# A change to a kernel

A Trainium2 kernel in Tile. Each change is traced through the code before it is run; then its result is given, and at the end why.

## The inputs

From the reference program:

~~~python
D_MODEL = 1024
BATCH = 1
SEQ = 1024
DEPTH = 1
POOL_WINDOWS = (2, 4, 8, 16)
POOL_WIDTH = D_MODEL // 2
POOL_GROUP = POOL_WIDTH // len(POOL_WINDOWS)
N_HEADS = 8
QK_NOPE = 64
QK_ROPE = 32
QK_HEAD = QK_NOPE + QK_ROPE
V_HEAD = 64
ATTN_WIDTH = N_HEADS * V_HEAD
Q_LORA = D_MODEL // 4
KV_LORA = D_MODEL // 8
MIX_WIDTH = POOL_WIDTH + ATTN_WIDTH
IN_SPLITS = (POOL_WIDTH, POOL_WIDTH, Q_LORA, KV_LORA, QK_ROPE, ATTN_WIDTH)
IN_WIDTH = sum(IN_SPLITS)
ROPE_THETA = 10000.0
Q_BLOCK = 128
EPS = 1e-6
kernel_name = "hybrid_pool_mla_adaln_encoder_layer"
_drawn_inputs = setup_inputs
def setup_inputs(seed: int = 0) -> dict:
    key = jax.random.key(seed)
    ks = jax.random.split(key, 20)
    L, D = DEPTH, D_MODEL
    nrm = lambda k, shape, fan: jax.random.normal(k, shape, jnp.float32) * fan ** -0.5
    gain = lambda k, shape: 1.0 + 0.05 * jax.random.normal(k, shape, jnp.float32)
    return {
        "x": jax.random.normal(ks[0], (BATCH, SEQ, D), jnp.float32),
        "c": jax.random.normal(ks[1], (BATCH, D), jnp.float32),
        "positions": jnp.tile(jnp.arange(SEQ, dtype=jnp.int32)[None, :], (BATCH, 1)),
        "ada_w": nrm(ks[2], (L, D, 3 * D), D) * 0.5,
        "ada_b": 0.02 * jax.random.normal(ks[3], (L, 3 * D), jnp.float32),
        "norm_g": gain(ks[4], (L, D)),
        "w_in": nrm(ks[5], (L, D, IN_WIDTH), D),
        "pool_w": nrm(ks[6], (L, len(POOL_WINDOWS), POOL_GROUP, POOL_GROUP), POOL_GROUP),
        "pool_scale": gain(ks[7], (L, POOL_WIDTH)),
        "g_q_lat": gain(ks[8], (L, Q_LORA)),
        "w_uq": nrm(ks[9], (L, Q_LORA, N_HEADS * QK_HEAD), Q_LORA),
        "g_kv_lat": gain(ks[10], (L, KV_LORA)),
        "w_ukv": nrm(ks[11], (L, KV_LORA, N_HEADS * (QK_NOPE + V_HEAD)), KV_LORA),
        "g_qnorm": gain(ks[12], (L, QK_HEAD)),
        "g_knorm": gain(ks[13], (L, QK_HEAD)),
        "w_out": nrm(ks[14], (L, MIX_WIDTH, D), MIX_WIDTH),
    }
def setup_inputs(seed=0):
    import zlib
    import numpy as np
    out = dict(_drawn_inputs(seed))
    spreads = {}
    factors = {'ada_b': 5.407,
     'norm_g': 5.913,
     'pool_scale': 8.0,
     'g_q_lat': 8.0,
     'w_uq': 4.902,
     'g_kv_lat': 8.0,
     'g_qnorm': 8.0,
     'g_knorm': 8.0}
    for name, (base, spread) in spreads.items():
        noise = np.random.default_rng([zlib.crc32(name.encode()), seed]).standard_normal(out[name].shape)
        drawn = base * np.exp(spread * noise) if base else spread * noise
        out[name] = __import__('jax').numpy.asarray(drawn.astype(out[name].dtype))
    for name, factor in factors.items():
        out[name] = (out[name] * factor).astype(out[name].dtype)
    return out
~~~

## The kernel

This version passes the check below. Parts that the changes do not touch are left out, as marked.

~~~python
from contextlib import ExitStack
import concourse.bass as bass
import concourse.tile as tile
from concourse import mybir
from concourse._compat import with_exitstack
from concourse.masks import make_identity
F32 = mybir.dt.float32
F32R = mybir.dt.float32r
F16 = mybir.dt.float16
I32 = mybir.dt.int32
AF = mybir.ActivationFunctionType
ALU = mybir.AluOpType
AX = mybir.AxisListType
PSUM = bass.MemoryType.PSUM
P = 128
S = 1024
D = 1024
NK = 8
H = 8
LAT = 416
HD = 96
HW = 97
VW = 130
EPS = 1e-6
WINDOWS = (2, 4, 8, 16)
MAGIC = 12582912.0
TWO_PI_PARTS = (6.28125, 0.001934051513671875, 1.255422830581665e-06, 2.430839973754928e-10)
INV_2PI = 0.15915494309189535
GC = 384
XH = 5
XS = (0, 1)
YX = (1, 2)
SMK = 0
SQ = 512
TBK = 4
YS = (7, 8, 9)
GTG = ("xl5", "xh6", "xl6", "xh7")
Y67 = (("xh0", "xl0"), ("xh2", "xl2"))
RT = ("xh4", "xl4", "xh5", "xh3")
LN2 = 0.6931471805599453
SM_AB, SM_NG, SM_GL, SM_PS, SM_INV, SM_EDGE, SM_N = 0, 24, 32, 35, 39, 55, 119
@with_exitstack
def body(ctx, tc, small, cond, xT, ada_sc, ada_sh, ada_gt, w_lat, w_fm, pool_w, w_uq, w_ukv, gains, pos, w_out, out):
    nc = tc.nc
    V, A, G, T, SY = nc.vector, nc.scalar, nc.gpsimd, nc.tensor, nc.sync
    def f32(ap):
        return ap.bitcast(F32)
    cp = ctx.enter_context(tc.tile_pool(name="const", bufs=1))
    wp = ctx.enter_context(tc.tile_pool(name="wring", bufs=2))
    xp = ctx.enter_context(tc.tile_pool(name="xsplit", bufs=1))
    def const(shape, name, dt=F32):
        return cp.tile(shape, dt, tag=name, name=name)
    sm = const([P, SM_N], "small")
    adab_s = sm[:, SM_AB:SM_AB + 24]
    ng_s = sm[:, SM_NG:SM_NG + 8]
# ... lines 56 to 58 left out
    edge_s = sm[:, SM_EDGE:SM_EDGE + 64]
    ident = const([P, P], "ident")
    make_identity(nc, ident)
    identr = const([P, P], "identr", F32R)
    V.tensor_copy(identr, ident)
    ones = const([P, P], "ones")
    V.memset(ones, 1.0)
    ebias = const([P, 1], "ebias")
    V.memset(ebias, 6.0 * LN2)
    ab1 = const([P, NK], "ab1")
    a_col = const([P, NK], "a_col")
    shift = const([P, NK], "shift")
    gate = const([P, NK], "gate")
    rstd = const([P, NK], "rstd")
    rb = const([P, S], "rb")
    bias_fm = const([P, 12], "bias_fm")
    vsc = const([P, 1], "vsc")
    ksc = const([P, 1], "ksc")
    esc = const([P, 1], "esc")
    xh = [xp.tile([P, S], F32R, tag=f"xh{k}", name=f"xh{k}") for k in range(NK)]
    xl = [xp.tile([P, S], F32R, tag=f"xl{k}", name=f"xl{k}") for k in range(NK)]
    def mod_col(dst, w, cb):
        V.scalar_tensor_tensor(w, w, 1.0, cb, ALU.mult, ALU.mult, accum_out=dst)
    def rsqrt0(y, v):
        V.tensor_scalar(y.bitcast(I32), v.bitcast(I32), 1, None, ALU.logical_shift_right)
        V.tensor_scalar(y.bitcast(I32), y.bitcast(I32), -1.0, 1597463007.0, ALU.mult, ALU.add)
    def rsqrt_(tmp, dst, ssq, n, d):
        v, t = tmp[:, 0, :n], tmp[:, 1, :n]
        V.tensor_scalar(v, ssq, 1.0 / d, EPS, ALU.mult, ALU.add)
        rsqrt0(dst, v)
        for _ in range(3):
            V.tensor_tensor(t, dst, dst, ALU.mult)
            V.scalar_tensor_tensor(t, t, -0.5, v, ALU.mult, ALU.mult)
            V.scalar_tensor_tensor(dst, t, 1.5, dst, ALU.add, ALU.mult)
    pre = ctx.enter_context(ExitStack())
    bank = pre.enter_context(tc.tile_pool(name="psB", bufs=7, space=PSUM))
    smallp = pre.enter_context(tc.tile_pool(name="psC", bufs=1, space=PSUM))
    def bk(name):
        return bank.tile([P, 512], F32, tag="b", name=name)
    def sbk(name):
        return smallp.tile([P, 512], F32, tag="sm", name=name)
    fm_ps = {}
    def fm_weights(i):
        raw = wp.tile([P, NK, P], F32, tag="raw", name=f"fraw{i}")
        SY.dma_start(raw, w_fm[i])
        hi = wp.tile([P, NK, P], F32R, tag="whi", name=f"whi{i}")
        lo = wp.tile([P, NK, P], F32R, tag="wlo", name=f"wlo{i}")
        for k in range(NK):
            ak = a_col[:, k:k + 1]
            A.activation(hi[:, k, :], raw[:, k, :], AF.Copy, scale=ak)
            V.scalar_tensor_tensor(lo[:, k, :], raw[:, k, :], ak, f32(hi[:, k, :]), ALU.mult, ALU.subtract)
        return raw, hi, lo
    def fm_bias(i, pb):
        G.tensor_tensor(pb, pb, shift.unsqueeze(2).broadcast_to([P, NK, P]), ALU.mult)
        for n in (4, 2, 1):
            G.tensor_tensor(pb[:, :n], pb[:, :n], pb[:, n:2 * n], ALU.add)
        psb = sbk(f"psb{i}")
        T.matmul(psb[:, 0:1], pb[:, 0, :], ones[:, 0:1], start=True, stop=True)
        V.tensor_copy(bias_fm[:, i:i + 1], psb[:, 0:1])
    def fm_mm(i, hi, lo, k0=0, k1=NK):
        if k0 == 0:
            fm_ps[i] = [bk(f"fps{i}_{n}") for n in range(2)]
        ps = fm_ps[i]
        for k in range(k0, k1):
            for j, (w, x_) in enumerate(((hi, xh), (hi, xl), (lo, xh))):
                for n in range(2):
                    T.matmul(ps[n], w[:, k, :], x_[k][:, n * 512:(n + 1) * 512],
                             start=(k == 0 and j == 0), stop=(k == NK - 1 and j == 2))
        return ps
    fm_w = {}
    def fm_tile(i):
        if i not in fm_w:
            fm_w[i] = fm_weights(i)
        raw, hi, lo = fm_w.pop(i)
        if i + 1 < 12:
            fm_w[i + 1] = fm_weights(i + 1)
        ps = fm_mm(i, hi, lo)
        fm_bias(i, raw)
        return ps
    tab = ctx.enter_context(ExitStack())
    tb = tab.enter_context(tc.tile_pool(name="tab", bufs=1, side="right"))
    TA = tb.tile([P, NK, 32], F32, tag="TA", name="TA")
    TB = tb.tile([P, NK, 32], F32, tag="TB", name="TB")
    krr = tb.tile([P, NK, 32], F32, tag="krr", name="krr")
    rqk = tb.tile([P, 2, NK, H], F32, tag="rqk", name="rqk")
    up = ctx.enter_context(ExitStack())
    mp = up.enter_context(tc.tile_pool(name="mid", bufs=1, side="right"))
    lat = mp.tile([P, NK, LAT], F32, tag="lat", name="lat")
    rlat = mp.tile([P, 2, NK], F32, tag="rlat", name="rlat")
    gn = rb[:, 704:896].rearrange("p (i c) -> p i c", i=2)
    ggk = mp.tile([P, 64], F32, tag="ggk", name="ggk")
    gqr, gkr = gn[:, 0, 64:], gn[:, 1, 64:]
    KA = krr
    KB = mp.tile([P, NK, 32], F32, tag="KB", name="KB")
    pos_i = mp.tile([P, NK], I32, tag="pos_i", name="pos_i")
    posf = mp.tile([P, NK], F32, tag="posf", name="posf")
    wu_tags = ("wuqh", "wuql", "wkvh", "wkvl")
    with ExitStack() as pa:
        ap = pa.enter_context(tc.tile_pool(name="pA", bufs=1))
        cb = ap.tile([P, D], F32, tag="cb", name="cb")
# ... lines 159 to 161 left out
        wlh = [ap.tile([P, LAT], F32R, tag=f"wlh{k}", name=f"wlh{k}") for k in range(NK)]
        wll = [ap.tile([P, LAT], F32R, tag=f"wll{k}", name=f"wll{k}") for k in range(NK)]
        wlr = [ap.tile([P, LAT], F32, tag=f"wlr{k}", name=f"wlr{k}") for k in range(NK)]
        sumsq = ap.tile([P, S], F32, tag="sumsq", name="sumsq")
        a_raw = ap.tile([P, NK], F32, tag="a_raw", name="a_raw")
        sh_raw = ap.tile([P, NK], F32, tag="sh_raw", name="sh_raw")
        NT1 = 7
        lps = [bk(f"lps{t}") for t in range(NT1)]
        def lat_mm(ps, t, k, passes=(0, 1, 2)):
            ts_ = slice(t * P, (t + 1) * P)
            for i in passes:
                l, r = ((xh, wlh), (xh, wll), (xl, wlh))[i]
                T.matmul(ps[:, :LAT], l[k][:, ts_], r[k], start=(k == 0 and i == 0),
                         stop=(k == NK - 1 and i == 2))
        ascs = []
        for k in range(NK):
            pool, tag = (wp, "raw") if k in (0, 1, 6, 7) else (mp, wu_tags[k - 2])
            ascs.append(pool.tile([P, D], F32, tag=tag, name=f"asc{k}"))
        def lat_prep(k):
            xr = ap.tile([P, S], F32, tag="xr", name=f"xr{k}", bufs=3)
# ... lines 182 to 191 left out
            G.tensor_tensor(xl[k], xr, f32(xh[k]), ALU.subtract)
            A.activation(wlh[k], wlr[k], AF.Copy, scale=a_col[:, k:k + 1])
            V.scalar_tensor_tensor(wll[k], wlr[k], a_col[:, k:k + 1], f32(wlh[k]), ALU.mult, ALU.subtract)
            return xr
        def lat_sq(k, xr):
            if k == 0:
                A.activation(sumsq, xr, AF.Square)
            else:
                sq = ap.tile([P, S], F32, tag="sq", name=f"sq{k}", bufs=2)
                A.activation(sq, xr, AF.Square)
                for eng, c_ in ((V, slice(0, SQ)), (G, slice(SQ, S))):
                    eng.tensor_tensor(sumsq[:, c_], sumsq[:, c_], sq[:, c_], ALU.add)
        def small_loads():
            SY.dma_start(gn, gains)
            SY.dma_start(pos_i, pos)
        def tables():
            V.tensor_tensor(ggk, gn[:, 0, 0:64], gn[:, 1, 0:64], ALU.mult)
            gm = rb[:, 512:704].rearrange("p (i c) -> p i c", i=3)
            p2 = ap.tile([P, 4], F32, tag="p2", name="p2")
            for i, g_ in enumerate((ggk, gqr, gkr)):
                n = g_.shape[1]
                V.scalar_tensor_tensor(gm[:, i, :n], g_, -1.0, g_, ALU.mult, ALU.max)
                V.tensor_reduce(p2[:, i:i + 1], gm[:, i, :n], AX.X, ALU.max)
            V.tensor_scalar(p2[:, 0:3], p2[:, 0:3], 1e-15, 1e15, ALU.max, ALU.min)
            V.tensor_scalar(p2[:, 0:3].bitcast(I32), p2[:, 0:3].bitcast(I32), 0x7F800000, None, ALU.bitwise_and)
            V.tensor_tensor(p2[:, 3:4], p2[:, 1:2], p2[:, 2:3], ALU.mult)
            V.tensor_tensor(p2[:, 3:4], p2[:, 3:4], p2[:, 0:1], ALU.max)
            V.tensor_scalar(esc, p2[:, 3:4], 1.0 / 1024.0, None, ALU.mult)
            V.reciprocal(ksc, p2[:, 3:4])
            V.tensor_scalar(ksc, ksc, 8.0, None, ALU.mult)
            V.tensor_scalar(gkr, gkr, p2[:, 1:2], None, ALU.mult)
            V.reciprocal(p2[:, 1:2], p2[:, 1:2])
            V.tensor_scalar(gqr, gqr, p2[:, 1:2], None, ALU.mult)
            ang, kk, sn, cs = (rb[:, j * P:j * P + P].rearrange("p (t c) -> p t c", t=NK) for j in range(4))
            V.tensor_copy(posf, pos_i)
            V.tensor_tensor(ang, posf.unsqueeze(2).broadcast_to([P, NK, 16]),
                            inv_s.unsqueeze(1).broadcast_to([P, NK, 16]), ALU.mult)
            for m in (4096.0, 1.0):
                V.tensor_scalar(kk, ang, INV_2PI / m, MAGIC, ALU.mult, ALU.add)
                V.tensor_scalar(kk, kk, MAGIC, None, ALU.subtract)
                for part in TWO_PI_PARTS:
                    V.scalar_tensor_tensor(ang, kk, -part * m, ang, ALU.mult, ALU.add)
            V.tensor_scalar(ang, ang, 3.1415925, -3.1415925, ALU.min, ALU.max)
            V.scalar_tensor_tensor(kk, ang, -1.0, ang, ALU.mult, ALU.max)
            V.tensor_scalar(kk, kk, -1.0, 1.5707963267948966, ALU.mult, ALU.add)
            A.activation(sn, ang, AF.Sin)
            A.activation(cs, kk, AF.Sin)
            for ta, tb_, g in ((TA, TB, gqr), (KA, KB, gkr)):
                for hf in range(2):
                    c_ = slice(hf * 16, hf * 16 + 16)
                    gb = g[:, c_].unsqueeze(1).broadcast_to([P, NK, 16])
                    V.tensor_tensor(ta[:, :, c_], cs, gb, ALU.mult)
                    V.tensor_tensor(tb_[:, :, c_], sn, gb, ALU.mult)
        xrs = {0: lat_prep(0)}
        for k in range(NK):
# ... lines 247 to 262 left out
        rsqrt_(ap.tile([P, 2, NK], F32, tag="rx", name="rx"), rstd, pst[:, :NK], NK, D)
# ... lines 264 to 267 left out
        for d in range(NK):
            if d < 4:
                ash = mp.tile([P, D], F32, tag=wu_tags[d], name=f"ash{d}")
            elif d < 7:
                ash = ap.tile([P, D], F32, tag="xr", name=f"ash{d}", bufs=3)
            else:
                ash = ap.tile([P, D], F32, tag="sq", name=f"ash{d}", bufs=2)
# ... lines 275 to 279 left out
        for t in range(NK):
            dg = ap.tile([P, P], F32, tag="dg", name=f"dg{t}", bufs=3)
# ... lines 282 to 289 left out
        lacc = ap.tile([P, LAT], F32, tag="lacc", name="lacc")
# ... lines 291 to 300 left out
        for t in range(NK):
            V.scalar_tensor_tensor(lat[:, t, :], lat[:, t, :], rstd[:, t:t + 1], lbias, ALU.mult, ALU.add)
            for j, (c0, c1) in enumerate(((0, 256), (256, 384))):
                jk = ap.tile([P, 256], F32, tag="ljk", name=f"ljk{t}{j}", bufs=2)
                A.activation(jk[:, :c1 - c0], lat[:, t, c0:c1], AF.Square, accum_out=lssq[:, j, t:t + 1])
        wuqh = mp.tile([P, 2, 768], F32R, tag="wuqh", name="wuqh")
        wuql = mp.tile([P, 2, 768], F32R, tag="wuql", name="wuql")
        wkvh = mp.tile([P, 1024], F32R, tag="wkvh", name="wkvh")
        wkvl = mp.tile([P, 1024], F32R, tag="wkvl", name="wkvl")
        for k in range(2):
            uqr = ap.tile([P, 768], F32, tag="xr", name=f"uqr{k}", bufs=3)
# ... lines 312 to 315 left out
        ukr = ap.tile([P, 1024], F32, tag="xr", name="ukr", bufs=3)
        SY.dma_start(ukr, w_ukv)
        A.activation(wkvh, ukr, AF.Copy, scale=glat_s[:, 2:3])
        V.scalar_tensor_tensor(wkvl, ukr, glat_s[:, 2:3], f32(wkvh), ALU.mult, ALU.subtract)
        rsqrt_(cp.tile([P, 2, NK], F32, tag="rq", name="rq"), rlat[:, 0, :], lssq[:, 0, :], NK, 256)
        rsqrt_(cp.tile([P, 2, NK], F32, tag="rk", name="rk"), rlat[:, 1, :], lssq[:, 1, :], NK, 128)
        sqv = ap.tile([P, 512], F32, tag="sq", name="sqv", bufs=2)
        A.activation(sqv, ukr[:, 512:], AF.Square, scale=glat_s[:, 2:3])
        pv = sbk("pv")
        T.matmul(pv, ones, sqv, start=True, stop=True)
# ... lines 326 to 333 left out
    qp = ctx.enter_context(tc.tile_pool(name="qkv", bufs=1, reuse_waits="tile"))
    QT = qp.tile([P, NK, H, HD], F32, tag="QT", name="QT")
    KT = qp.tile([P, NK, H, HD], F32, tag="KT", name="KT")
    VT = qp.tile([P, NK, H, VW], F16, tag="VT", name="VT")
    G.memset(VT[:, :, :, 64:65], 1.0)
    yp = [qp.tile([P, S], F32, tag="yp0", name="yp0")]
    upl = up.enter_context(tc.tile_pool(name="pU", bufs=1, side="right"))
    ssq = upl.tile([P, 2, NK, H], F32, tag="ssq", name="ssq")
    kr2 = upl.tile([P, NK], F32, tag="kr2", name="kr2")
    rkv = upl.tile([P, NK], F32, tag="rkv", name="rkv")
    V.tensor_scalar(rkv, rlat[:, 1, :], vsc, None, ALU.mult)
    def rope_key():
        V.tensor_tensor(KA, lat[:, :, 384:416], KA, ALU.mult)
        V.tensor_tensor(KB, lat[:, :, 384:416], KB, ALU.mult)
        V.tensor_tensor(krr[:, :, 0:16], KA[:, :, 0:16], KB[:, :, 16:32], ALU.subtract)
        V.tensor_tensor(krr[:, :, 16:32], KA[:, :, 16:32], KB[:, :, 0:16], ALU.add)
    def rb_mul(dst, ps):
        for n in range(2):
            V.tensor_tensor(dst[:, n * 512:(n + 1) * 512], ps[n], rb[:, n * 512:(n + 1) * 512], ALU.mult)
    def up_tr(t):
        pt = sbk(f"pt{t}")
        for j in range(3):
            T.transpose(pt[:, j * P:(j + 1) * P], lat[:, t, j * P:(j + 1) * P], ident)
        lth = upl.tile([P, 3, P], F32R, tag="lth", name=f"lth{t}", bufs=2)
        ltl = upl.tile([P, 3, P], F32R, tag="ltl", name=f"ltl{t}", bufs=2)
        p3 = pt[:, :384].rearrange("p (j c) -> p j c", j=3)
        A.activation(lth, p3, AF.Copy)
        V.tensor_tensor(ltl, p3, f32(lth), ALU.subtract)
        return lth, ltl
    def up_tok(t, lth, ltl):
# ... lines 364 to 384 left out
        A.activation(pkv[0], pkv[0], AF.Square, scale=rk)
# ... lines 386 to 389 left out
        jk = upl.tile([P, 32], F32, tag="jk", name=f"jk{t}", bufs=2)
        A.activation(jk, lat[:, t, 384:416], AF.Square, accum_out=kr2[:, t:t + 1])
    def up_norm():
        V.tensor_tensor(ssq[:, 1], ssq[:, 1], kr2.unsqueeze(2).broadcast_to([P, NK, H]), ALU.add)
        tmp = upl.tile([P, 2, P], F32, tag="lth", name="rh", bufs=2)
        rsqrt_(tmp, rqk.rearrange("p a t h -> p (a t h)"), ssq.rearrange("p a t h -> p (a t h)"), 2 * NK * H, 96)
        V.tensor_scalar(rqk[:, 0], rqk[:, 0], 128.0 * HD ** -0.5, None, ALU.mult)
        V.tensor_scalar(rqk[:, 1], rqk[:, 1], ksc, None, ALU.mult)
    rb_mul(yp[0], fm_ps[0])
    raw, hi, lo = fm_w.pop(1)
# ... lines 400 to 406 left out
        nxt = up_tr(t + 1) if t + 1 < NK else None
        up_tok(t, *lt)
        lt = nxt
    A.activation(yp[0], yp[0], AF.Silu, bias=bias_fm[:, 0:1])
# ... lines 411 to 413 left out
    gp = ctx.enter_context(tc.tile_pool(name="gates", bufs=1, reuse_waits="tile"))
    yp += [gp.tile([P, S], F32, tag=f"yp{i}", name=f"yp{i}") for i in range(1, 4)]
    dpx = ctx.enter_context(ExitStack())
    dp = dpx.enter_context(tc.tile_pool(name="pD", bufs=1, side="right", reuse_waits="tile"))
    def pool_sums(gi, ps):
        w = WINDOWS[gi]
        u = dp.tile([P, S + 16], F32, tag="t0", name=f"u{gi}")
# ... lines 421 to 424 left out
        A.activation(uc, uc, AF.Identity, bias=bias_fm[:, 2 * gi + 1:2 * gi + 2])
        s_ = gp.tile([P, S + 16], F32, tag="gT0", name=f"s{gi}_0")
        G.tensor_tensor(s_[:, 1:S + 15], u[:, 0:S + 14], u[:, 1:S + 15], ALU.add)
        lo_, m = 1, 1
        for lev in range(gi):
            n_ = gp.tile([P, S + 16], F32, tag=f"gT{1 - lev % 2}", name=f"s{gi}_{lev + 1}")
# ... lines 431 to 439 left out
        dh = gp.tile([P, S], F32R, tag="gT2", name=f"dh{gi}")
        dl = gp.tile([P, S], F32R, tag="gT3", name=f"dl{gi}")
# ... lines 442 to 444 left out
    def pool_map(gi, dh, dl):
        pwr = dp.tile([P, P], F32, tag="pwr", name=f"pwr{gi}")
        SY.dma_start(pwr, pool_w[gi])
        pwh = dp.tile([P, P], F32R, tag="pwh", name=f"pwh{gi}")
        pwl = dp.tile([P, P], F32R, tag="pwl", name=f"pwl{gi}")
# ... lines 450 to 458 left out
    def up_tail(t):
        V.tensor_tensor(QT[:, t], QT[:, t], rqk[:, 0, t, :].unsqueeze(2).broadcast_to([P, H, HD]), ALU.mult)
        V.tensor_tensor(KT[:, t, :, 0:64], KT[:, t, :, 0:64],
                        rqk[:, 1, t, :].unsqueeze(2).broadcast_to([P, H, 64]), ALU.mult)
        V.tensor_tensor(KT[:, t, :, 64:], krr[:, t, :].unsqueeze(1).broadcast_to([P, H, 32]),
                        rqk[:, 1, t, :].unsqueeze(2).broadcast_to([P, H, 32]), ALU.mult)
        ra = dp.tile([P, H, 32], F32, tag="ra", name=f"ra{t}")
        rbt = dp.tile([P, H, 32], F32, tag="rbt", name=f"rbt{t}")
        V.tensor_tensor(ra, QT[:, t, :, 64:], TA[:, t, :].unsqueeze(1).broadcast_to([P, H, 32]), ALU.mult)
        V.tensor_tensor(rbt, QT[:, t, :, 64:], TB[:, t, :].unsqueeze(1).broadcast_to([P, H, 32]), ALU.mult)
        V.tensor_tensor(QT[:, t, :, 64:80], ra[:, :, 0:16], rbt[:, :, 16:32], ALU.subtract)
        V.tensor_tensor(QT[:, t, :, 80:96], ra[:, :, 16:32], rbt[:, :, 0:16], ALU.add)
# ... lines 471 to 477 left out
        ps = fm_tile(2 * gi + 1) if gi else fm_ps[1]
# ... lines 479 to 486 left out
    def gate_tile(i, ps):
        gT[i] = gp.tile([P, S], F32, tag=f"gT{i}", name=f"gT{i}")
        rb_mul(gT[i], ps)
        A.activation(gT[i], gT[i], AF.Silu, bias=bias_fm[:, 8 + i:9 + i])
    gate_tile(0, fm_tile(8))
    ps = fm_tile(9)
# ... lines 493 to 497 left out
    dp = dpx.enter_context(tc.tile_pool(name="pD2", bufs=1, side="right", reuse_waits="tile"))
    ep = ctx.enter_context(tc.tile_pool(name="pE", bufs=2, reuse_waits="tile"))
    qs, ks, mx = {}, {}, {}
    rs = [bk, bk]
    srcs = {}
    def src_init(b, tiles):
        srcs[b] = tiles
        for w in range(2):
            V.memset(tiles[w][:, :, :, 0:1], 0.0)
            V.memset(tiles[w][:, :, :, HW:], 0.0)
        V.memset(tiles[1][:, 0, :, 0:1], 1.0)
    def conv_hi(h, w, t0=0, t1=NK):
        V.tensor_copy(srcs[h % 2][w][:, 0, t0:t1, 1:HW], (QT, KT)[w][:, t0:t1, h, :])
    def conv_lo(h, w, eng, t0=0, t1=NK):
        s_ = srcs[h % 2][w]
        eng.tensor_tensor(s_[:, 1, t0:t1, 1:HW], (QT, KT)[w][:, t0:t1, h, :], s_[:, 0, t0:t1, 1:HW], ALU.subtract)
    def turn(h, w):
        if h == 0:
            d_ = (dp.tile([P, 2, S], F16, tag="t2", name="q0") if w == 0 else
                  dp.tile([P, 2, S], F16, tag="t3", name="k0"))
        else:
            d_ = xp.tile([P, 2, S], F16, tag=f"x{'hl'[w]}{h % 3}", name=f"{'qk'[w]}{h}")
        SY.dma_start_transpose(d_.rearrange("p a (t c) -> p (a t) c", c=P),
                               srcs[h % 2][w].rearrange("p a t c -> p (a t c)"))
        (qs, ks)[w][h] = (d_[:, 0], d_[:, 1])
    def prep_max(h, qt, n, r=None):
        if qt == 0 and n == 0:
            mx[h] = ep.tile([P, NK, 2], F32, tag="mx", name=f"mx{h}")
        ps = rs[n if r is None else r](f"rs{h}{qt}{n}")
        T.matmul(ps, qs[h][0][:HW, qt * P:(qt + 1) * P], ks[h][0][:HW, n * 512:(n + 1) * 512],
                 start=True, stop=True)
        V.tensor_reduce(mx[h][:, qt, n:n + 1], ps, AX.X, ALU.max)
    nms = {}
    def prep_nm(h, hf):
        nms[h, hf] = ep.tile([P, 4], F32R, tag="nm", name=f"nm{h}{hf}")
        V.tensor_reduce(nms[h, hf], mx[h][:, hf * 4:hf * 4 + 4, :], AX.X, ALU.max, negate=True)
    def prep_row(h, hf):
        nm = nms[h, hf]
        ps = rs[0](f"row{h}{hf}")
        for i in range(4):
            T.matmul(ps[0:1, i * P:(i + 1) * P], nm[:, i:i + 1], identr, start=True, stop=True)
        A.activation(qs[h][0][0:1, hf * 512:hf * 512 + 512], ps[0:1, :], AF.Copy)
    src_init(0, [dp.tile([P, 2, NK, P], F16, tag=f"t{w}", name=f"src0{w}") for w in range(2)])
    for w in (1, 0):
        conv_hi(0, w)
        conv_lo(0, w, V)
        turn(0, w)
    gate_tile(2, fm_tile(10))
    raw, hi, lo = fm_w.pop(11)
    for j in range(8):
        ps = fm_mm(11, hi, lo, j, j + 1)
        if j >= 2:
            prep_max(0, j - 2, 0)
            prep_max(0, j - 2, 1)
        if j == 4:
            src_init(1, [xp.tile([P, 2, NK, P], F16, tag=f"x{a}3", name=f"src1{a}") for a in "hl"])
            for w in (1, 0):
                conv_hi(1, w)
                conv_lo(1, w, G)
                turn(1, w)
        if j == 5:
            prep_nm(0, 0)
        if j == 6:
            prep_row(0, 0)
    fm_bias(11, raw)
    gT[3] = gp.tile([P, S], F32, tag="gT3", name="gT3")
    rb_mul(gT[3], ps)
    pre.close()
    ctx.enter_context(tc.manual_schedule())
    stp = ctx.enter_context(tc.tile_pool(name="psS", bufs=2, space=PSUM, reuse_waits="tile"))
    avp = ctx.enter_context(tc.tile_pool(name="psV", bufs=1, space=PSUM, reuse_waits="tile"))
    rsp = ctx.enter_context(tc.tile_pool(name="psR", bufs=1, space=PSUM, reuse_waits="tile"))
    rs[0] = lambda name: rsp.tile([P, 512], F32, tag="rx", name=name)
    rs[1] = lambda name: rsp.tile([P, 512], F32, tag="ry", name=name)
    slots = {"p": ["xh4", "xl4", "xh5"], "a": ["xl5", "xh6", "xl6", "xh7"]}
    cnt = [0]
    jobs = [(h, st_ // 4, st_ % 4) for h in range(H) for st_ in range(8)]
    stt, pfs, pas = {}, {}, {}
    def scores(i, n):
        h, hf, kp = jobs[i]
        if n == 0:
            stt[i] = stp.tile([P, 2, 512], F32, tag="st", name=f"st{h}{hf}{kp}")
        qh_, ql_ = qs[h]
        kh_, kl_ = ks[h]
        c_ = slice(hf * 512, hf * 512 + 512)
        kt = kp * 2 + n
        for a, (l, r) in enumerate(((kh_, qh_), (kh_, ql_), (kl_, qh_))):
            T.matmul(stt[i][:, n, :], l[:HW, kt * P:(kt + 1) * P], r[:HW, c_], start=(a == 0), stop=(a == 2))
    def expo(i):
        h, hf, kp = jobs[i]
        pfs[i] = xp.tile([P, 2, 512], F32, tag=slots["p"][i % 3], name=f"p{h}{hf}{kp}")
        A.activation(pfs[i], stt.pop(i), AF.Exp, bias=ebias, scale=esc)
    def p_hi(i):
        h, hf, kp = jobs[i]
        pas[i] = xp.tile([P, 2, 2, 512], F16, tag=slots["a"][i % 4], name=f"ph{h}{hf}{kp}")
        A.activation(pas[i][:, 0], pfs[i], AF.Copy)
    def p_lo(i, eng, c_):
        eng.tensor_tensor(pas[i][:, 1, :, c_], pfs[i][:, :, c_], pas[i][:, 0, :, c_], ALU.subtract)
    avt = {}
    opair = {}
    def attend(i, n):
        h, hf, kp = jobs[i]
        if kp == 0 and n == 0:
            avt[0] = avp.tile([P, 2, 512], F32, tag="av", name=f"av{h}{hf}")
        kt = kp * 2 + n
        pa_ = pas[i]
        for qt in range(4):
            o_ = avt[0][:, qt // 2, (qt % 2) * 256:(qt % 2) * 256 + 129]
            first = kt == 0 and qt % 2 == 0
            T.matmul(o_, pa_[:, 0, n, qt * P:(qt + 1) * P], VT[:, kt, h, 0:129], start=first, stop=False,
                     skip_group_check=True)
            T.matmul(o_[:, 0:65], pa_[:, 1, n, qt * P:(qt + 1) * P], VT[:, kt, h, 0:65], start=False,
                     stop=kt == NK - 1, skip_group_check=True)
    ovs = {}
    def out_copy(i):
        h, hf, kp = jobs[i]
        a4 = avt[0].rearrange("p b (i c) -> p (b i) c", i=2)
        ov = ovs[h, hf] = rb[:, hf * 512:hf * 512 + 260].rearrange("p (i c) -> p i c", i=4)
        A.activation(ov, a4[:, :, 64:129], AF.Copy)
        V.tensor_tensor(ov[:, :, 1:], a4[:, :, 0:64], ov[:, :, 1:], ALU.add)
    def out_norm(i):
        h, hf, kp = jobs[i]
        ov = ovs.pop((h, hf))
        rec = ep.tile([P, 4, 1], F32, tag="rec", name=f"rec{h}{hf}")
        V.tensor_scalar(rec, ov[:, :, 0:1], vsc, None, ALU.mult)
        V.reciprocal(rec, rec)
        if h % 2 == 0 and hf == 0:
            opair[0] = xp.tile([P, 2, 4, P], F32, tag="xl7", name=f"op{h}")
        V.tensor_tensor(opair[0][:, hf, :, (h % 2) * 64:(h % 2) * 64 + 64], ov[:, :, 1:],
                        rec.broadcast_to([P, 4, 64]), ALU.mult)
    last = []
    def out_tr(i, pt=None):
        h, hf, kp = jobs[i]
        pt = rs[0](f"yt{h}{hf}") if pt is None else pt
        for j in range(4):
            T.transpose(pt[:, j * P:(j + 1) * P], opair[0][:, hf, j, :], ident)
        c_ = slice(hf * 512, hf * 512 + 512)
        if h < H - 1:
            V.tensor_tensor(gT[h // 2][:, c_], pt, gT[h // 2][:, c_], ALU.mult)
        else:
            if hf == 0:
                last.append(dp.tile([P, S], F32, tag="t3", name="ylast"))
            V.tensor_copy(last[0][:, c_], pt)
    yh, yl = [None] * NK, [None] * NK
    yq, yk = [], []
    def y_split(k, halves=(0, 1), parts=(0, 1)):
        if not yq:
            yq.append(qp.tile([P, 6, S], F32R, tag="QT", name="yq"))
            yk.append(qp.tile([P, 6, S], F32R, tag="KT", name="yk"))
        if 0 in halves and 0 in parts and k < 6:
            t_, j = (yq, yk)[k // 3][0], 2 * (k % 3)
            yh[k], yl[k] = t_[:, j], t_[:, j + 1]
        elif 0 in halves and 0 in parts:
            yh[k] = xp.tile([P, S], F32R, tag=Y67[k - 6][0], name=f"yh{k}")
            yl[k] = xp.tile([P, S], F32R, tag=Y67[k - 6][1], name=f"yl{k}")
        y = (yp + gT)[k]
        c_ = slice(halves[0] * 512, halves[-1] * 512 + 512)
        if 0 in parts:
            A.activation(yh[k][:, c_], y[:, c_], AF.Copy)
        if 1 in parts:
            V.tensor_tensor(yl[k][:, c_], y[:, c_], f32(yh[k][:, c_]), ALU.subtract)
    ow = {}
    def out_load(d):
        raw = wp.tile([P, NK, P], F32, tag="raw", name=f"oraw{d}")
        SY.dma_start(raw, w_out[d])
        ow[d] = [raw]
    def out_split(d, halves=(0, 1), parts=(0, 1), eng=V):
        if 0 in halves and 0 in parts:
            ow[d].append(wp.tile([P, NK, P], F32R, tag="whi", name=f"ohi{d}"))
            ow[d].append(wp.tile([P, NK, P], F32R, tag="wlo", name=f"olo{d}"))
        raw, hi, lo = ow[d]
        c_ = slice(halves[0] * 4, halves[-1] * 4 + 4)
        if 0 in parts:
            A.activation(hi[:, c_], raw[:, c_], AF.Copy)
        if 1 in parts:
            eng.tensor_tensor(lo[:, c_], raw[:, c_], f32(hi[:, c_]), ALU.subtract)
    gc = {}
    def gate_cols(d):
        agt = xp.tile([P, D], F32, tag=GTG[d % 4], name=f"agt{d}")
        SY.dma_start(agt, ada_gt[d])
        gc[d] = agt
    extra = {}
    XE = G
    def at(h, step, f, *a):
        extra.setdefault((h, step), []).append((f, a))
    at(4, 0, out_load, 0)
    at(4, 0, out_load, 1)
    for n in range(2):
        for part in range(2):
            for d in range(2):
                at(XH + d, XS[part] + 4 * n, out_split, d, (n,), (part,), XE)
            at(6 + n, YX[part] + 4 - 4 * n, y_split, 0, (n,), (part,))
    xr, ps = {}, {}
    def res_load(d):
        xr[d] = xp.tile([P, S], F32, tag=RT[d % 4], name=f"xres{d}")
        SY.dma_start(xr[d], xT[d])
    def new(d):
        if d % 3:
            t_ = stp.tile([P, 2, 512], F32, tag="st", name=f"ops{d}")
            ps[d] = [t_[:, 0], t_[:, 1]]
        else:
            ps[d] = [rs[n](f"ops{d}_{n}") for n in range(2)]
    def fill(d, k0, k1, ns=(0, 1)):
        hi, lo = ow[d][1:]
        for k in range(k0, k1):
            for j, (w_, y_) in enumerate(((hi, yh), (hi, yl), (lo, yh))):
                for n in ns:
                    T.matmul(ps[d][n], w_[:, k, :], y_[k][:, n * 512:(n + 1) * 512],
                             start=(k == 0 and j == 0), stop=(k == NK - 1 and j == 2))
    def out_end(d, n):
        c_ = slice(n * 512, n * 512 + 512)
        V.scalar_tensor_tensor(xr[d][:, c_], ps[d][n], gate[:, d:d + 1], xr[d][:, c_], ALU.mult, ALU.add)
        if d == NK - 1:
            SY.dma_start(out[d][:, c_], xr[d][:, c_])
        elif n:
            SY.dma_start(out[d], xr[d])
    at(7, 8, new, 0)
    for k in range(3):
        at(7, 8 + k, fill, 0, k, k + 1)
    for k in range(1, 4):
        at(7, YS[k - 1], y_split, k)
    LAG = 3
    ONE = (3, 7)
    for i in range(len(jobs) + LAG + 1):
        live = i < len(jobs)
        h, step = i // 8, i % 8
        a_ = i - LAG
        av_ok = 0 <= a_ < len(jobs)
        nxt = h + 1 < H
        mh, mq = (h, step + 6) if step < 2 else (h + 1, step - 2)
        do_max = live and mh < H
        if live:
            scores(i, 0)
        if live and step == 3:
            prep_row(h, 1)
        if live and step == 7 and nxt:
            prep_row(h + 1, 0)
        if do_max:
            prep_max(mh, mq, 0, 1 if step in ONE else 0)
        if live and h + 2 < H and step >= 4:
            c_ = (1 - (step - 4) // 2, step % 2 * 4, step % 2 * 4 + 4)
            conv_hi(h + 2, *c_)
            conv_lo(h + 2, c_[0], G, *c_[1:])
            if step % 2:
                turn(h + 2, c_[0])
        if 0 <= a_ - 1 < len(jobs) and jobs[a_ - 1][2] == 3:
            out_norm(a_ - 1)
        if live:
            scores(i, 1)
            expo(i)
        if av_ok:
            attend(a_, 0)
        if 0 <= i - 2 < len(jobs):
            p_lo(i - 2, V, slice(GC, 512))
            pfs.pop(i - 2)
        if do_max:
            prep_max(mh, mq, 1, 1)
            if mq in (3, 7):
                prep_nm(mh, mq // 4)
        if 0 <= a_ - 2 < len(jobs) and jobs[a_ - 2][2] == 3 and jobs[a_ - 2][0] % 2:
            out_tr(a_ - 2, None if live else stp.tile([P, 2, 512], F32, tag="st", name="yt7")[:, 0])
        if av_ok:
            attend(a_, 1)
            if jobs[a_][2] == 3:
                out_copy(a_)
            pas.pop(a_)
        if 0 <= i - 1 < len(jobs):
            p_hi(i - 1)
            p_lo(i - 1, G, slice(0, GC))
        for f, a in extra.pop((min(h, H - 1), i - 8 * min(h, H - 1)), []):
            f(*a)
    assert not extra
    for k in range(4, 7):
        y_split(k)
    fill(0, 3, 7)
    out_tr(len(jobs) - 1, avp.tile([P, 2, 512], F32, tag="av", name="ytl")[:, 0])
    A.activation(gT[3], gT[3], AF.Silu, bias=bias_fm[:, 11:12])
    cb2 = dp.tile([P, D], F32, tag="t0", name="cb2")
    SY.dma_start(cb2, cond)
    A.activation(cb2, cb2, AF.Silu)
    V.tensor_tensor(gT[3], last[0], gT[3], ALU.mult)
    y_split(7)
    for d in range(2):
        res_load(d)
# ... lines 782 to 784 left out
    new(1)
    fill(1, 0, 4)
    fill(0, 7, 8)
    for d in range(NK):
        mod_col(gate[:, d:d + 1], gc.pop(d), cb2)
        if d + 4 < NK:
            gate_cols(d + 4)
        if d == 3:
            out_split(2)
    V.tensor_tensor(gate, gate, adab_s[:, 16:24], ALU.add)
    fill(1, 4, 8)
    for d in range(2, NK):
        if d + 1 < NK:
# ... lines 798 to 815 left out
_INV = [1.0, 0.5623413324356079, 0.3162277638912201, 0.17782793939113617, 0.10000000149011612,
# ... lines 817 to 822 left out
    def cols(v):
        return v.reshape(-1, P).T
# ... lines 825 to 856 left out
def kernel(**inputs):
# ... lines 858 to 864 left out
    for name, a in arrays.items():
        feed[f"in_{name}"] = a
        args.append(nc.dram_tensor(f"in_{name}", a.shape, mybir.dt.from_np(a.dtype), kind="ExternalInput").ap())
    args.append(nc.dram_tensor("out_0_dram", (NK, P, S), F32, kind="ExternalOutput").ap())
# ... lines 869 to 873 left out
~~~

## The check

Each version is built for the chip and then run in the instruction-level simulator with its race detector on. The run must end, and the outputs must be finite and agree with the reference within bounds. A version can fail by a data race, a semaphore race, a deadlock, NaN or inf, wrong values, a read of memory that it has not written, or a refusal by the build. The simulator fills memory that was never written with NaN and refuses most reads of bytes that still belong to an earlier tile. Tile gives a tile its slot at its first write; tiles of one tag take their slots in the order in which the code first writes them, while other ready work may be reordered; a deadlock over slots is found when the kernel is built.

## Change 1, to the kernel above

~~~diff
--- before.py
+++ after.py
@@ -33,10 +33,14 @@
 SMK = 0
 SQ = 512
 TBK = 4
-YS = (7, 8, 9)
+YS = (8, 9, 10, 11, 12, 13)
+NF = 6
+LAG = 6
+RR = (1,)
+RS = 4
+ONE = ()
 GTG = ("xl5", "xh6", "xl6", "xh7")
-Y67 = (("xh0", "xl0"), ("xh2", "xl2"))
-RT = ("xh4", "xl4", "xh5", "xh3")
+RT = ("xh4", "xl4", "xh5", "xh1")
 LN2 = 0.6931471805599453
 SM_AB, SM_NG, SM_GL, SM_PS, SM_INV, SM_EDGE, SM_N = 0, 24, 32, 35, 39, 55, 119
 @with_exitstack
@@ -75,6 +79,7 @@
     vsc = const([P, 1], "vsc")
     ksc = const([P, 1], "ksc")
     esc = const([P, 1], "esc")
+    nesc = const([P, 1], "nesc")
     xh = [xp.tile([P, S], F32R, tag=f"xh{k}", name=f"xh{k}") for k in range(NK)]
     xl = [xp.tile([P, S], F32R, tag=f"xl{k}", name=f"xl{k}") for k in range(NK)]
     def mod_col(dst, w, cb):
@@ -217,6 +222,7 @@
             V.tensor_tensor(p2[:, 3:4], p2[:, 1:2], p2[:, 2:3], ALU.mult)
             V.tensor_tensor(p2[:, 3:4], p2[:, 3:4], p2[:, 0:1], ALU.max)
             V.tensor_scalar(esc, p2[:, 3:4], 1.0 / 1024.0, None, ALU.mult)
+            V.tensor_scalar(nesc, p2[:, 3:4], -1.0 / 1024.0, None, ALU.mult)
             V.reciprocal(ksc, p2[:, 3:4])
             V.tensor_scalar(ksc, ksc, 8.0, None, ALU.mult)
             V.tensor_scalar(gkr, gkr, p2[:, 1:2], None, ALU.mult)
@@ -522,21 +528,21 @@
         (qs, ks)[w][h] = (d_[:, 0], d_[:, 1])
     def prep_max(h, qt, n, r=None):
         if qt == 0 and n == 0:
-            mx[h] = ep.tile([P, NK, 2], F32, tag="mx", name=f"mx{h}")
+            mx[h] = ep.tile([P, 4, 2], F32, tag="mx", name=f"mx{h}")
         ps = rs[n if r is None else r](f"rs{h}{qt}{n}")
         T.matmul(ps, qs[h][0][:HW, qt * P:(qt + 1) * P], ks[h][0][:HW, n * 512:(n + 1) * 512],
                  start=True, stop=True)
         V.tensor_reduce(mx[h][:, qt, n:n + 1], ps, AX.X, ALU.max)
     nms = {}
-    def prep_nm(h, hf):
-        nms[h, hf] = ep.tile([P, 4], F32R, tag="nm", name=f"nm{h}{hf}")
-        V.tensor_reduce(nms[h, hf], mx[h][:, hf * 4:hf * 4 + 4, :], AX.X, ALU.max, negate=True)
-    def prep_row(h, hf):
-        nm = nms[h, hf]
-        ps = rs[0](f"row{h}{hf}")
+    def prep_nm(h):
+        nms[h] = ep.tile([P, 4], F32R, tag="nm", name=f"nm{h}")
+        V.tensor_reduce(nms[h], mx[h], AX.X, ALU.max, negate=True)
+    def prep_row(h):
+        nm = nms[h]
+        ps = rs[0](f"row{h}")
         for i in range(4):
             T.matmul(ps[0:1, i * P:(i + 1) * P], nm[:, i:i + 1], identr, start=True, stop=True)
-        A.activation(qs[h][0][0:1, hf * 512:hf * 512 + 512], ps[0:1, :], AF.Copy)
+        A.activation(qs[h][0][0:1, 0:512], ps[0:1, :], AF.Copy)
     src_init(0, [dp.tile([P, 2, NK, P], F16, tag=f"t{w}", name=f"src0{w}") for w in range(2)])
     for w in (1, 0):
         conv_hi(0, w)
@@ -546,7 +552,7 @@
     raw, hi, lo = fm_w.pop(11)
     for j in range(8):
         ps = fm_mm(11, hi, lo, j, j + 1)
-        if j >= 2:
+        if 2 <= j < 6:
             prep_max(0, j - 2, 0)
             prep_max(0, j - 2, 1)
         if j == 4:
@@ -556,9 +562,9 @@
                 conv_lo(1, w, G)
                 turn(1, w)
         if j == 5:
-            prep_nm(0, 0)
+            prep_nm(0)
         if j == 6:
-            prep_row(0, 0)
+            prep_row(0)
     fm_bias(11, raw)
     gT[3] = gp.tile([P, S], F32, tag="gT3", name="gT3")
     rb_mul(gT[3], ps)
@@ -569,54 +575,89 @@
     rsp = ctx.enter_context(tc.tile_pool(name="psR", bufs=1, space=PSUM, reuse_waits="tile"))
     rs[0] = lambda name: rsp.tile([P, 512], F32, tag="rx", name=name)
     rs[1] = lambda name: rsp.tile([P, 512], F32, tag="ry", name=name)
-    slots = {"p": ["xh4", "xl4", "xh5"], "a": ["xl5", "xh6", "xl6", "xh7"]}
-    cnt = [0]
     jobs = [(h, st_ // 4, st_ % 4) for h in range(H) for st_ in range(8)]
-    stt, pfs, pas = {}, {}, {}
+    stt, pfs, pas, pts, bps = {}, {}, {}, {}, {}
+    ring = [0]
+    def a_tile(shape, name):
+        pool, tag = ((xp, "xl5"), (xp, "xh6"), (xp, "xl6"), (xp, "xh7"),
+                     (wp, "whi"), (wp, "wlo"), (wp, "whi"), (wp, "wlo"))[ring[0] % 8]
+        ring[0] += 1
+        return pool.tile(shape, F16, tag=tag, name=name)
     def scores(i, n):
-        h, hf, kp = jobs[i]
+        h, hf, j = jobs[i]
         if n == 0:
-            stt[i] = stp.tile([P, 2, 512], F32, tag="st", name=f"st{h}{hf}{kp}")
+            if hf and j in RR:
+                stt[i] = [rs[m](f"st{h}{hf}{j}") for m in range(2)]
+            else:
+                t_ = stp.tile([P, 2, 512], F32, tag="st", name=f"st{h}{hf}{j}")
+                stt[i] = [t_[:, 0], t_[:, 1], t_]
         qh_, ql_ = qs[h]
         kh_, kl_ = ks[h]
-        c_ = slice(hf * 512, hf * 512 + 512)
-        kt = kp * 2 + n
-        for a, (l, r) in enumerate(((kh_, qh_), (kh_, ql_), (kl_, qh_))):
-            T.matmul(stt[i][:, n, :], l[:HW, kt * P:(kt + 1) * P], r[:HW, c_], start=(a == 0), stop=(a == 2))
+        if hf == 0:
+            kt = j * 2 + n
+            for a, (l, r) in enumerate(((kh_, qh_), (kh_, ql_), (kl_, qh_))):
+                T.matmul(stt[i][n], l[:HW, kt * P:(kt + 1) * P], r[:HW, 0:512], start=(a == 0), stop=(a == 2))
+            return
+        qt = 4 + j
+        for a, (l, r) in enumerate(((qh_, kh_), (qh_, kl_), (ql_, kh_))):
+            T.matmul(stt[i][n], l[:HW, qt * P:(qt + 1) * P], r[:HW, n * 512:(n + 1) * 512],
+                     start=(a == 0), stop=(a == 2))
+        if n == 0:
+            bps[i] = ep.tile([P, 2], F32, tag="bp", name=f"bp{h}{j}")
+        V.tensor_reduce(bps[i][:, n:n + 1], stt[i][n], AX.X, ALU.max)
+        if n == 1:
+            b_ = bps[i]
+            V.tensor_scalar(b_[:, 0:1], b_[:, 0:1], b_[:, 1:2], nesc, ALU.max, ALU.mult)
+            V.tensor_scalar(b_[:, 0:1], b_[:, 0:1], 6.0 * LN2, None, ALU.add)
     def expo(i):
-        h, hf, kp = jobs[i]
-        pfs[i] = xp.tile([P, 2, 512], F32, tag=slots["p"][i % 3], name=f"p{h}{hf}{kp}")
-        A.activation(pfs[i], stt.pop(i), AF.Exp, bias=ebias, scale=esc)
+        h, hf, j = jobs[i]
+        pfs[i] = xp.tile([P, 2, 512], F32, tag=("xh4", "xl4", "xh5")[i % 3], name=f"p{h}{hf}{j}")
+        st = stt.pop(i)
+        bias = bps.pop(i)[:, 0:1] if hf else ebias
+        if len(st) == 3:
+            A.activation(pfs[i], st[2], AF.Exp, bias=bias, scale=esc)
+        else:
+            for n in range(2):
+                A.activation(pfs[i][:, n], st[n], AF.Exp, bias=bias, scale=esc)
     def p_hi(i):
-        h, hf, kp = jobs[i]
-        pas[i] = xp.tile([P, 2, 2, 512], F16, tag=slots["a"][i % 4], name=f"ph{h}{hf}{kp}")
+        h, hf, j = jobs[i]
+        pas[i] = a_tile([P, 2, 2, 512], f"ph{h}{hf}{j}")
         A.activation(pas[i][:, 0], pfs[i], AF.Copy)
     def p_lo(i, eng, c_):
         eng.tensor_tensor(pas[i][:, 1, :, c_], pfs[i][:, :, c_], pas[i][:, 0, :, c_], ALU.subtract)
+    def p_turn(i):
+        h, hf, j = jobs[i]
+        if hf:
+            pts[i] = a_tile([P, 2 * NK, P], f"pt{h}{j}")
+            SY.dma_start_transpose(pts[i], pas.pop(i).rearrange("p a n c -> p (a n c)"))
     avt = {}
     opair = {}
     def attend(i, n):
-        h, hf, kp = jobs[i]
-        if kp == 0 and n == 0:
+        h, hf, j = jobs[i]
+        if j == 0 and n == 0:
             avt[0] = avp.tile([P, 2, 512], F32, tag="av", name=f"av{h}{hf}")
-        kt = kp * 2 + n
-        pa_ = pas[i]
-        for qt in range(4):
+        def acc(qt, kt, hi, lo):
             o_ = avt[0][:, qt // 2, (qt % 2) * 256:(qt % 2) * 256 + 129]
-            first = kt == 0 and qt % 2 == 0
-            T.matmul(o_, pa_[:, 0, n, qt * P:(qt + 1) * P], VT[:, kt, h, 0:129], start=first, stop=False,
-                     skip_group_check=True)
-            T.matmul(o_[:, 0:65], pa_[:, 1, n, qt * P:(qt + 1) * P], VT[:, kt, h, 0:65], start=False,
-                     stop=kt == NK - 1, skip_group_check=True)
+            T.matmul(o_, hi, VT[:, kt, h, 0:129], start=kt == 0 and qt % 2 == 0, stop=False, skip_group_check=True)
+            T.matmul(o_[:, 0:65], lo, VT[:, kt, h, 0:65], start=False, stop=kt == NK - 1, skip_group_check=True)
+        if hf == 0:
+            for qt in range(4):
+                c_ = slice(qt * P, (qt + 1) * P)
+                acc(qt, j * 2 + n, pas[i][:, 0, n, c_], pas[i][:, 1, n, c_])
+            if n:
+                pas.pop(i)
+        else:
+            for kt in range(4 * n, 4 * n + 4):
+                acc(j, kt, pts[i][:, kt], pts[i][:, NK + kt])
     ovs = {}
     def out_copy(i):
-        h, hf, kp = jobs[i]
+        h, hf, _ = jobs[i]
         a4 = avt[0].rearrange("p b (i c) -> p (b i) c", i=2)
         ov = ovs[h, hf] = rb[:, hf * 512:hf * 512 + 260].rearrange("p (i c) -> p i c", i=4)
         A.activation(ov, a4[:, :, 64:129], AF.Copy)
         V.tensor_tensor(ov[:, :, 1:], a4[:, :, 0:64], ov[:, :, 1:], ALU.add)
     def out_norm(i):
-        h, hf, kp = jobs[i]
+        h, hf, _ = jobs[i]
         ov = ovs.pop((h, hf))
         rec = ep.tile([P, 4, 1], F32, tag="rec", name=f"rec{h}{hf}")
         V.tensor_scalar(rec, ov[:, :, 0:1], vsc, None, ALU.mult)
@@ -627,7 +668,7 @@
                         rec.broadcast_to([P, 4, 64]), ALU.mult)
     last = []
     def out_tr(i, pt=None):
-        h, hf, kp = jobs[i]
+        h, hf, _ = jobs[i]
         pt = rs[0](f"yt{h}{hf}") if pt is None else pt
         for j in range(4):
             T.transpose(pt[:, j * P:(j + 1) * P], opair[0][:, hf, j, :], ident)
@@ -648,8 +689,9 @@
             t_, j = (yq, yk)[k // 3][0], 2 * (k % 3)
             yh[k], yl[k] = t_[:, j], t_[:, j + 1]
         elif 0 in halves and 0 in parts:
-            yh[k] = xp.tile([P, S], F32R, tag=Y67[k - 6][0], name=f"yh{k}")
-            yl[k] = xp.tile([P, S], F32R, tag=Y67[k - 6][1], name=f"yl{k}")
+            pool, th, tl = ((xp, "xh0", "xl0"), (dp, "t1", "t2"))[k - 6]
+            yh[k] = pool.tile([P, S], F32R, tag=th, name=f"yh{k}")
+            yl[k] = pool.tile([P, S], F32R, tag=tl, name=f"yl{k}")
         y = (yp + gT)[k]
         c_ = slice(halves[0] * 512, halves[-1] * 512 + 512)
         if 0 in parts:
@@ -663,8 +705,9 @@
         ow[d] = [raw]
     def out_split(d, halves=(0, 1), parts=(0, 1), eng=V):
         if 0 in halves and 0 in parts:
-            ow[d].append(wp.tile([P, NK, P], F32R, tag="whi", name=f"ohi{d}"))
-            ow[d].append(wp.tile([P, NK, P], F32R, tag="wlo", name=f"olo{d}"))
+            for m, tag in enumerate(("whi", "wlo")):
+                ow[d].append(xp.tile([P, NK, P], F32R, tag=f"x{'hl'[m]}{d + 2}", name=f"o{tag}{d}") if d < 2 else
+                             wp.tile([P, NK, P], F32R, tag=tag, name=f"o{tag}{d}"))
         raw, hi, lo = ow[d]
         c_ = slice(halves[0] * 4, halves[-1] * 4 + 4)
         if 0 in parts:
@@ -712,64 +755,60 @@
         elif n:
             SY.dma_start(out[d], xr[d])
     at(7, 8, new, 0)
-    for k in range(3):
+    for k in range(NF):
         at(7, 8 + k, fill, 0, k, k + 1)
-    for k in range(1, 4):
+    for k in range(1, 7):
         at(7, YS[k - 1], y_split, k)
-    LAG = 3
-    ONE = (3, 7)
     for i in range(len(jobs) + LAG + 1):
         live = i < len(jobs)
         h, step = i // 8, i % 8
         a_ = i - LAG
         av_ok = 0 <= a_ < len(jobs)
-        nxt = h + 1 < H
-        mh, mq = (h, step + 6) if step < 2 else (h + 1, step - 2)
-        do_max = live and mh < H
+        do_max = live and step < 4 and h + 1 < H
+        e_ = i - 1 if 0 <= i - 1 < len(jobs) else None
         if live:
             scores(i, 0)
-        if live and step == 3:
-            prep_row(h, 1)
-        if live and step == 7 and nxt:
-            prep_row(h + 1, 0)
         if do_max:
-            prep_max(mh, mq, 0, 1 if step in ONE else 0)
-        if live and h + 2 < H and step >= 4:
-            c_ = (1 - (step - 4) // 2, step % 2 * 4, step % 2 * 4 + 4)
+            prep_max(h + 1, step, 0, 1 if step in ONE else 0)
+        if live and h + 2 < H and step < 4:
+            c_ = (1 - step // 2, step % 2 * 4, step % 2 * 4 + 4)
             conv_hi(h + 2, *c_)
             conv_lo(h + 2, c_[0], G, *c_[1:])
             if step % 2:
                 turn(h + 2, c_[0])
         if 0 <= a_ - 1 < len(jobs) and jobs[a_ - 1][2] == 3:
             out_norm(a_ - 1)
+        if e_ is not None and jobs[e_][1] == 0:
+            expo(e_)
+        if 0 <= i - 2 < len(jobs):
+            p_hi(i - 2)
+            p_lo(i - 2, G, slice(0, GC))
+        if e_ is not None and jobs[e_][1]:
+            expo(e_)
         if live:
             scores(i, 1)
-            expo(i)
         if av_ok:
             attend(a_, 0)
-        if 0 <= i - 2 < len(jobs):
-            p_lo(i - 2, V, slice(GC, 512))
-            pfs.pop(i - 2)
+        if 0 <= i - 3 < len(jobs):
+            p_lo(i - 3, V, slice(GC, 512))
+            pfs.pop(i - 3)
+            p_turn(i - 3)
         if do_max:
-            prep_max(mh, mq, 1, 1)
-            if mq in (3, 7):
-                prep_nm(mh, mq // 4)
+            prep_max(h + 1, step, 1, 1)
+            if step == 3:
+                prep_nm(h + 1)
+        if live and step == RS and h + 1 < H:
+            prep_row(h + 1)
         if 0 <= a_ - 2 < len(jobs) and jobs[a_ - 2][2] == 3 and jobs[a_ - 2][0] % 2:
             out_tr(a_ - 2, None if live else stp.tile([P, 2, 512], F32, tag="st", name="yt7")[:, 0])
         if av_ok:
             attend(a_, 1)
             if jobs[a_][2] == 3:
                 out_copy(a_)
-            pas.pop(a_)
-        if 0 <= i - 1 < len(jobs):
-            p_hi(i - 1)
-            p_lo(i - 1, G, slice(0, GC))
         for f, a in extra.pop((min(h, H - 1), i - 8 * min(h, H - 1)), []):
             f(*a)
     assert not extra
-    for k in range(4, 7):
-        y_split(k)
-    fill(0, 3, 7)
+    fill(0, NF, 7)
     out_tr(len(jobs) - 1, avp.tile([P, 2, 512], F32, tag="av", name="ytl")[:, 0])
     A.activation(gT[3], gT[3], AF.Silu, bias=bias_fm[:, 11:12])
     cb2 = dp.tile([P, D], F32, tag="t0", name="cb2")
~~~

### Trace

1. Hunks in order.
- Constants: `YS` grows to six steps, `NF = 6`, `LAG = 6`, `RR = (1,)`, `RS = 4`, `ONE = ()`; `Y67` goes; `RT` ends in "xh1". `XH = 5` and `XS = (0, 1)` are not touched.
- `nesc`, one [P,1] constant, written in `tables`.
- `mx` shrinks to [P,4,2]; `prep_nm` and `prep_row` cover only queries 0..511.
- The preamble on j = 2..5 makes four maxima pairs instead of six.
- `a_tile`: a ring of eight over xl5, xh6, xl6, xh7 and two slots each of whi and wlo.
- `scores`: half 1 puts queries on the partitions, takes row maxima into `bp`, and uses rx/ry for j = 1.
- `expo`, `p_turn`, `attend`: per-row bias, DMA transpose of half 1, transposed stationary operands.
- `y_split`: k = 6 on xh0/xl0, k = 7 on dp t1/t2.
- `out_split`: d = 0 on xh2/xl2, d = 1 on xh3/xl3.
- Main loop: reordered calls; `fill(0, NF, 7)` afterwards.

2. `nesc`. It is written by `V.tensor_scalar(nesc, p2[:, 3:4], -1.0 / 1024.0, ...)`, next to `esc`, from the same source, inside `tables`. Its first read is `V.tensor_scalar(b_[:, 0:1], b_[:, 0:1], b_[:, 1:2], nesc, ALU.max, ALU.mult)` in the main loop. Both pointer scalars are F32, so they have the same dtype, as the Trainium skill's VectorE page requires of two scalars in one instruction. The result is -esc·max, then +6·LN2, matching `ebias` plus the row shift. The call site of `tables` is in left-out lines, but `esc` depends on the same call.

3. Does half 1 see a wrong row 0? `src_init` zeroes row 0 of q and sets it to 1 for k's high part. `prep_row` now writes only `[0:1, 0:512]`, so queries 512..1023 keep 0 there and the product has no shift. The bias supplies it instead. The values agree.

4. Is the transposed layout right? `pas` is [P,2,2,512] F16, flat 2048 columns, 16 blocks of 128. Block t < 8 is the high part at key t·128; block 8+t is the low part. `acc(j, kt, pts[i][:, kt], pts[i][:, NK + kt])` reads exactly those. Output quarter j is queries 512 + j·128, matching `qt = 4 + j`. The accumulators: for j = 0, kt = 0 the start flag clears the bank; j = 1 starts without it, and its columns 256..384 have clear bits, so the first write overwrites, as the Trainium skill's PSUM page describes. j = 2 opens the second bank. This is sound.

5. Does the ring of eight hold? Take job numbers relative to a head; loop L runs `p_hi(L-2)` and `p_turn(L-3)`. Allocation order: p0 (L2), T7 of the earlier head, p1, p2, p3, p4 (L6), p5, T4 (L7), p6, T5 (L8), p7, T6 (L9), next p0, T7 (L10). The entry eight later reuses the slot. p6 at L8 takes p0, last read by `attend` at L6. p7 at L9 takes p1, read at L7. T6 at L9 takes p2, read at L8. The next p0 at L10 takes p3, read at L9. Next p2 at L12 takes T4, read at L10. Next p4 at L14 takes T5, read at L11. Each last read precedes the new writer in the code. Every tile is 4096 bytes per partition, as the whi and wlo slots are. The ring closes.

6. `st`, `p` and rx/ry. `scores(i)` takes one of two st slots; slot i-2 was read by `expo(i-2)` at loop i-1. `expo(L-1)` reuses the slot of job L-4, whose last readers are at loop L-1. For j = 1 (step 5) rx and ry are taken after `prep_row` at step 4; `out_tr` takes rx at steps 3 and 7, after the `expo` at step 6. No reversed order appears.

7. Late y tiles. `y_split(6)` on xh0/xl0 runs at step 13 of head 7. Heads using that tag are 3 and 6 (`h % 3`), and head 6 is finished. `y_split(7)` uses t1/t2, last held by src01 and q0, finished long before; 4096 bytes match. `xres3` on xh1 comes after head 7's scores. These hold.

8. `out_split` on xh2/xl2. Is xh2 free when the first part is written? The schedule is `at(XH + d, XS[part] + 4 * n, out_split, d, (n,), (part,), XE)`. With d = 0, n = 0, part 0 this is head 5, step 0, i = 40. There `A.activation(hi[:, c_], raw[:, c_], AF.Copy)` first writes the tile with tag `f"x{'hl'[m]}{d + 2}"` = xh2, and the step 41 part writes xl2.

Who holds xh2? `turn` places head h in `tag=f"x{'hl'[w]}{h % 3}"`. Head 5 gives 5 % 3 = 2, so q5 is xh2 and k5 is xl2, written at h = 3, where `h + 2` is 5. Readers: `prep_max` for head 5 at h = 4, then `scores(i, n)` for i = 40..47, each with `qs[5]` and `ks[5]`. The pool `xsplit` has bufs=1, so each tag has one slot.

Thus at the end of i = 40 the ScalarE write needs a slot whose tile is still read by TensorE through i = 47. The old tile cannot be released before `scores(47, 1)`.

9. Can those scores run without ScalarE passing that write? The Trainium skill's PSUM page states the ScalarE queue is strict FIFO, and this stretch is under `tc.manual_schedule()`. At the point of the write, ScalarE has issued `expo(39)` and the `p_hi` for job 38. `expo(40)` is issued in loop 41, behind the blocked write. Tile st40 occupies one st slot and st41 the other, since half 0 has four jobs, all on `stp`. `scores(42, 0)` needs st40's slot, which needs `expo(40)`. `expo(40)` is behind the write to xh2, and that write is behind `scores(47, 1)`. The cycle is closed: ScalarE → TensorE (47) → TensorE (42) → ScalarE.

Could other ready work be moved around it? The order here is manual. Even letting that one activation slip is limited by its own users, but nothing in the printed lines lets ScalarE defer it.

10. The same check for d = 1: xh3/xl3 hold src1, whose last conversion is head 7 at h = 5, steps 0..3. The write at head 6 step 0 comes later, so it is free. Before the change d = 0 took whi/wlo slots, which explains why `XH = 5` was safe then; the ring now occupies those.

11. Weighing. The riskier-looking arithmetic and the ring close. One fault stands: `out_split(0)` claims xh2 at i = 40 while q5 still has reads through i = 47, and the wait is circular on every schedule that keeps the written order. Slot cycles are found when the kernel is built, so the forecast is a deadlock reported there.

Verdict before the run: it deadlocks (chance of passing: 4 in 100).

### Result

The version deadlocked.

~~~text
DeadlockException: Deadlock detected!
Tile owhi0_3898 (needed by I-3900, InstActivation from kernel.py::714) is waiting for a slot of tag 'xh2' of pool 'xsplit' (bufs=1); all of that tag's slots are held by q5_3336.
Tile st502_3945 (needed by I-3946, InstMatmult from kernel.py::599) is waiting for a slot of tag 'st' of pool 'psS' (bufs=2); all of that tag's slots are held by st500_3858, st501_3901.
If the tiles on a line above must be live at the same time, raise bufs= for their tag or give some of them another tag.
  line 908, in kernel: with _tile.TileContext(nc) as tc:
~~~

## Trying a fix

Step 8 of the trace found this fault and step 9 its cycle: `owhi0` is refused the single `xh2` slot that `q5` holds, and `st502`, which is job 42, is refused `st`, both slots being held by `st500` and `st501`. The uncured line is `XH = 5`.

~~~diff
--- before.py
+++ after.py
@@ -28,5 +28,5 @@
 INV_2PI = 0.15915494309189535
 GC = 384
-XH = 5
+XH = 6
 XS = (0, 1)
 YX = (1, 2)
~~~

With `XH = 6` tile 0 is split from i = 48, after `scores(47, 1)` ends the reads of q5 and k5, and no later head takes xh2 or xl2. Tile 1 is split in head 7 on xh3/xl3, idle since head 7's conversions at h = 5. Both end at i = 61, before `fill(0, ...)` starts at i = 64, and every key is still popped. The remaining risk is a fault that the deadlock hid, or one resting on left-out lines. Chance of passing: 85 in 100.

The patched version passed the check.

The patch passed the check, though it was not run on a chip, and it cures the fault: tile 0 first claims xh2 once q5 is finished. The forecast's "Both end at i = 61" holds for tile 1; tile 0 ends at i = 53. The patch gives up a head's lead for both splits. By the code tile 1 could have stayed in head 6, with tile 0 alone moved there; no run tested that.

## Why change 1 failed

A tile that takes a tag with one slot waits for the previous holder's last access, and no instruction behind its first write on an in-order engine may be needed to reach that access. Here it applies through the pool line of `xsplit`, the tag formula in `turn` and the written order kept under `manual_schedule`. Before the change the two splits took the whi/wlo slots of `wring`, which no head's q or k used, so `XH = 5` was safe.

On a chip. The build stops while the instructions are being ordered, so no program exists and nothing reaches a chip.

The trace in hindsight. Steps 8 and 9 decided it, and their numbers recount.

Step 6 is false in "slot i-2 was read by `expo(i-2)`" as a rule for every job. With job 5 of a head on rx/ry, job 6 takes job 3's `st` slot and job 7 takes job 4's. The conclusion holds, since those expos are earlier still.

Step 2 rests the `tables` call on left-out lines. The patched version keeps the ring, the transposes, rx/ry and `nesc`, so the doubts of steps 2 to 7 are settled for the check. No second fault showed.

To carry over. When a change moves a tile to a tag with one slot, list every holder of that tag by its index formula, and compare the holder's last access with the loop trip of the new tile's first write on its in-order engine. An access that comes later is fatal only if reaching it needs that write or an instruction behind it. With more slots the same holds once every slot of the tag is held and it is true of every holder's last access.
